# A change to a kernel

A Trainium2 kernel in raw Bass. Each change is traced through the code before it is run; then its result is given, and at the end why.

## The inputs

From the reference program:

~~~python
D_MODEL = 1024
BATCH = 1
SEQ = 1024
DEPTH = 2
PLE_DIM = 256
N_EVEN = (DEPTH + 1) // 2
N_ODD = DEPTH // 2
RMS_EPS = 1e-6
Q_BLOCK = 128
FOX_HEADS = 8
FOX_HEAD_DIM = 64
MLA_HEADS = 8
MLA_Q_LORA = 384
MLA_KV_LORA = 256
MLA_NOPE = 64
MLA_ROPE = 32
MLA_V = 64
ROPE_THETA = 10000.0
EVEN_SPLITS = (FOX_HEADS * FOX_HEAD_DIM, FOX_HEADS * FOX_HEAD_DIM, FOX_HEADS * FOX_HEAD_DIM,
               FOX_HEADS, MLA_Q_LORA, MLA_KV_LORA, MLA_ROPE)
EVEN_IN = sum(EVEN_SPLITS)
EVEN_MIX = FOX_HEADS * FOX_HEAD_DIM + MLA_HEADS * MLA_V
S5_CH = 512
S5_GROUP_CH = 16
S5_GROUPS = S5_CH // S5_GROUP_CH
S5_STATE = 64
GDN_HEADS = 4
GDN_HEAD_DIM = 128
GDN_W = GDN_HEADS * GDN_HEAD_DIM
GDN_CONV = 4
GDN_CHUNK = 64
ODD_SPLITS = (S5_CH, 3 * GDN_W, GDN_HEADS, GDN_HEADS, GDN_W)
ODD_IN = sum(ODD_SPLITS)
ODD_MIX = S5_CH + GDN_W
MOE_GROUPS = 4
MOE_PER_GROUP = 8
N_EXPERTS = MOE_GROUPS * MOE_PER_GROUP
MOE_TOP_K = 2
MOE_FF = 512
MOE_BLOCK = 128
~~~

The reference program's inputs, by name, type and shape:

~~~text
x: float32 [1, 1024, 1024]
p: float32 [2, 1, 1024, 256]
positions: int32 [1, 1024]
norm_mix: float32 [2, 1024]
norm_ffn: float32 [2, 1024]
ev_w_in: float32 [1, 1024, 2216]
fox_b_f: float32 [1, 8]
fox_q_norm: float32 [1, 64]
fox_k_norm: float32 [1, 64]
mla_q_a_norm: float32 [1, 384]
mla_w_q_up: float32 [1, 384, 768]
mla_kv_a_norm: float32 [1, 256]
mla_w_kv_up: float32 [1, 256, 1024]
mla_q_norm: float32 [1, 96]
mla_k_norm: float32 [1, 96]
ev_w_out: float32 [1, 1024, 1024]
od_w_in: float32 [1, 1024, 2568]
s5_a_re: float32 [1, 32, 64]
s5_a_im: float32 [1, 32, 64]
s5_b_re: float32 [1, 32, 64, 16]
s5_b_im: float32 [1, 32, 64, 16]
s5_c_re: float32 [1, 32, 16, 64]
s5_c_im: float32 [1, 32, 16, 64]
s5_d: float32 [1, 512]
s5_log_step: float32 [1, 32]
s5_w_glu: float32 [1, 512, 512]
s5_b_glu: float32 [1, 512]
gdn_conv_w: float32 [1, 4, 1536]
gdn_a_log: float32 [1, 4]
gdn_dt_bias: float32 [1, 4]
gdn_o_norm: float32 [1, 128]
od_w_out: float32 [1, 1024, 1024]
moe_w_group: float32 [2, 1024, 4]
moe_b_group: float32 [2, 4]
moe_w_expert: float32 [2, 1024, 32]
moe_b_expert: float32 [2, 32]
moe_w_gate: float32 [2, 32, 1024, 512]
moe_w_up: float32 [2, 32, 1024, 512]
moe_w_down: float32 [2, 32, 512, 1024]
ple_w_proj: float32 [2, 256, 1024]
ple_norm: float32 [2, 1024]
ple_w_gate: float32 [2, 1024, 1024]
ple_b_gate: float32 [2, 1024]
~~~

## The kernel

This version passes the check below. Parts that the changes do not touch are left out, as marked.

~~~python
from contextlib import ExitStack, contextmanager
import itertools
import math
import concourse.bass as bass
from concourse import mybir
F32 = mybir.dt.float32
BF16 = mybir.dt.bfloat16
I32 = mybir.dt.int32
U32 = mybir.dt.uint32
ALU = mybir.AluOpType
ACT = mybir.ActivationFunctionType
AX = mybir.AxisListType
P = 128
D = 1024
S = 1024
NT = S // P
KD = D // P
EPS = 1e-6
SLAB = 512
FOX_HEADS, FOX_HD = 8, 64
# ... lines 21 to 99 left out
def sbuf(nc, ctx, name, shape, dt=F32):
    return ctx.enter_context(nc.sbuf_tensor(f"{name}_{next(NUMBER)}", shape, dt))
def psum(nc, ctx, name, shape, dt=F32):
    return ctx.enter_context(nc.psum_tensor(f"{name}_{next(NUMBER)}", shape, dt))
def keep_busy(pe, c, bank, count):
    for _ in range(count):
        pe.matmul(bank[:, 0:P], c.ident[:], c.ident[:], start=True, stop=True)
# ... lines 107 to 133 left out
    half = MLA_ROPE // 2
# ... lines 135 to 146 left out
        self.rows, self.scale, self.q, self.k, self.v, self.out = rows, scale, q, k, v, out
def attention(nc, c, both, heads, pt, dv, xt, s5_t, loads):
# ... lines 149 to 151 left out
    HALF = NT // 2
# ... lines 153 to 158 left out
    with ExitStack() as ctx:
# ... lines 160 to 165 left out
        spread = sbuf(nc, ctx, "spread", [P, HALF, 2, dv])
        zeros = sbuf(nc, ctx, "zeros", [P, D])
        scores = [psum(nc, ctx, f"scores{u}", [P, 2 * SLAB]) for u in range(2)]
# ... lines 169 to 171 left out
        with stage(nc, "qk_turned", "qk_act", "qk_dve", "scored", "maxed", "exped", "low0_turned", "low1_turned",
# ... lines 173 to 212 left out
            def _(pe):
# ... lines 214 to 224 left out
                def score(n, u):
                    p, i = n // NT, n % NT
                    if i == 0:
                        pe.wait_ge(qk_act, 4 * (p + 1))
                        pe.wait_ge(qk_dve, 4 * (p + 1))
                    holder = n - 2 if 1 <= i < HALF else n - 1
                    if holder >= 0:
                        pe.wait_ge(exped, 2 * holder + u + 1)
                    for a in range((i + 4) // 4):
                        w = min(SLAB, (i + 1) * P - a * SLAB)
                        pe.matmul(bank(n, u)[:, a * SLAB:a * SLAB + w], qkt[0:kind(p).rows, p % 2, u, 0, i * P:(i + 1) * P],
                                  qkt[0:kind(p).rows, p % 2, u, 1, a * SLAB:a * SLAB + w], start=True, stop=False, skip_group_check=True)
                    pe.matmul(bank(n, u)[:, i * P:(i + 1) * P], c.ident16[:], c.causal16[:], start=False, stop=True,
                              skip_group_check=True).then_inc(scored, 1)
                def turn(n, u):
                    i = n % NT
                    pe.wait_ge(exped, 2 * n + u + 1)
                    if n:
                        pe.wait_ge(low_out[u], n)
                    for t in range(min(4, i + 1)):
                        last = pe.transpose(turn_low[u][:, t * P:(t + 1) * P], probs[:, u, n % 2, t * P:(t + 1) * P], c.ident[:])
                    last.then_inc(low_turned[u], 1)
                    if i >= HALF:
                        claim_high()
                        for t in range(4, i + 1):
                            last = pe.transpose(turn_high[:, (t - 4) * P:(t - 3) * P], probs[:, u, n % 2, t * P:(t + 1) * P], c.ident[:])
                        last.then_inc(high_turned[u], 1)
                        before_high.append((high_out[u], wide_steps(n) + 1))
                def mix(p, g):
# ... lines 254 to 261 left out
                    for k in range(blocks):
                        at = max(0, k - HALF * g) * P
                        for u in range(2):
                            last = pe.matmul(po[u * dv:(u + 1) * dv, at:SLAB], kind(p).v(head(p, u), k),
                                             pt[:, u, k + (0 if g else HALF), at:SLAB], start=(k == 0), stop=(k == blocks - 1),
                                             skip_group_check=True)
# ... lines 268 to 306 left out
            def _(act):
# ... lines 308 to 313 left out
                def exp(n, u):
# ... lines 315 to 322 left out
                    act.activation(probs[:, u, n % 2, 0:(i + 1) * P], bank(n, u), ACT.Exp, bias=nmax[:, n % 2, u:u + 1],
                                   accum_out=total[:, (n // NT) % 2, i, u:u + 1]).then_inc(exped, 1)
                def copy_low(n):
                    place, m = low(n, 1)
                    act.wait_ge(low_turned[1], n + 1)
                    act.activation(place, turn_low[1][:, 0:m * P].rearrange("p (k q) -> p k q", q=P), ACT.Copy).then_inc(low_out[1], 1)
                def copy_high(n):
                    place, m = high(n, 0)
# ... lines 331 to 358 left out
            def _(dve):
# ... lines 360 to 370 left out
                def copy_low(n):
                    place, m = low(n, 0)
                    dve.wait_ge(low_turned[0], n + 1)
                    dve.tensor_copy(place, turn_low[0][:, 0:m * P].rearrange("p (k q) -> p k q", q=P)).then_inc(low_out[0], 1)
                def copy_high(n):
                    place, m = high(n, 1)
# ... lines 377 to 429 left out
    step(dve.scalar_tensor_tensor(out=s, in0=s, scalar=2.0, in1=z, op0=ALU.mult, op1=ALU.mult))
# ... lines 431 to 437 left out
        step(dve.scalar_tensor_tensor(out=angle, in0=turns, scalar=-part, in1=angle, op0=ALU.mult, op1=ALU.add))
# ... lines 439 to 444 left out
    half = MLA_ROPE // 2
# ... lines 446 to 464 left out
def even_projections(nc, c, t, j, layer, h, xt, room, fq, fk, fv, queries, keys, values, selected, joint):
    A, B = FOX_HEADS + Q_LORA, KV_LORA + MLA_ROPE
# ... lines 467 to 476 left out
    normed = flat(keys)[:, 0:2 * D].rearrange("p (a n) -> p a n", a=2)
    gain_x, junk = flat(keys)[:, 2 * D:3 * D], flat(keys)[:, 3 * D:4 * D]
    half = MLA_ROPE // 2
    angle, turns, quarter = [flat(values)[:, D + a * NT * half:D + (a + 1) * NT * half].rearrange("p (t n) -> p t n", t=NT) for a in range(3)]
    w_fq, w_fk, w_fv = slab_place(h[:, 0:4]), slab_place(h[:, 4:8]), slab_place(h[:, 0:4])
    w_kv, kv_t = h[:, 4:6], h[:, 6:8]
    logits, c_q = raw_a[:, :, 0:FOX_HEADS], raw_a[:, :, FOX_HEADS:A]
# ... lines 484 to 487 left out
    scale = FOX_HD ** -0.5
    with scope(joint) as ctx:
# ... lines 490 to 497 left out
        bias = sbuf(nc, ctx, "bias", [P, FOX_HEADS])
        pos_i = sbuf(nc, ctx, "pos_i", [P, NT], I32)
        pos, inv = sbuf(nc, ctx, "pos", [P, NT]), sbuf(nc, ctx, "inv", [P, half])
        ms, rms, rstd = [sbuf(nc, ctx, n, [P, NT]) for n in ("ms", "rms", "rstd")]
# ... lines 502 to 508 left out
        turned = [psum(nc, ctx, f"turned{a}", [P, 2 * SLAB]) for a in range(2)]
        acc = psum(nc, ctx, "acc", [P, 4, SLAB])
# ... lines 511 to 516 left out
        with stage(nc, *names, joint=joint) as (block, sems):
# ... lines 518 to 544 left out
            def _(pe):
# ... lines 546 to 548 left out
                def product(n, xs, i, weights, k_of, cols, width):
                    claim(n)
                    for k in range(k_of):
                        last = pe.matmul(acc[:, n % 4, 0:width], xs[:, k, tile_of(i)], weights[:, k, cols], start=(k == 0), stop=(k == k_of - 1))
                    last.then_inc(e["products"], 1)
# ... lines 554 to 623 left out
            def _(act):
                def square(i):
                    act.wait_ge(e[f"x{i}_in"], 16)
                    if i:
                        act.wait_ge(e["squares"], i)
                    act.activation(junk, h[:, i, :], ACT.Square, accum_out=ms[:, i:i + 1]).then_inc(e["squares"], 1)
# ... lines 630 to 632 left out
                def copy(i):
                    act.wait_ge(e["turns"], i + 1)
                    act.activation(*xt_tile(i), ACT.Copy).then_inc(e["copied_even"], 1)
# ... lines 636 to 645 left out
                def square_kv(i):
                    act.activation(sq[:, 0:KV_LORA], c_kv[:, i, :], ACT.Square, accum_out=ms_kv[:, i:i + 1]).then_inc(e["kv_squares"], 1)
                    act.wait_ge(e["kv_squares"], i + 1)
                def copy_q(i):
                    act.wait_ge(e["q_turned"], i + 1)
                    act.activation(q_t[:, :, tile_of(i)], turned_q[i % 2].rearrange("p (k t) -> p k t", k=KQ), ACT.Copy).then_inc(e["q_copied"], 1)
# ... lines 652 to 657 left out
                act.dma_start(gain_x, row(t["norm_mix"][layer]).to_broadcast([P, D])).then_inc(e["gain_in"], 16)
# ... lines 659 to 703 left out
                for n in range(3 * NT):
                    a, i = n // NT, n % NT
                    place = (fq[:, i, :, 0:FOX_HD], fk[:, i, :, 0:FOX_HD], fv[:, i])[a]
# ... lines 707 to 716 left out
            def _(pool):
# ... lines 718 to 724 left out
                pool.memset(fq[:, :, :, FOX_HD], 1.0 / scale).then_inc(e["columns"], 1)
            @block.vector
            def _(dve):
# ... lines 728 to 730 left out
                def copy(i):
                    dve.wait_ge(e["turns"], i + 1)
                    dve.tensor_copy(*xt_tile(i)).then_inc(e["copied_odd"], 1)
                def mean_kv(g):
                    four = slice(4 * g, 4 * g + 4)
                    dve.wait_ge(e["kv_squares"], 4 * g + 4)
                    dve.tensor_scalar(ms_kv[:, four], ms_kv[:, four], 1.0 / KV_LORA, EPS, ALU.mult, ALU.add).then_inc(e["kv_means"], 1)
# ... lines 738 to 750 left out
                def head_mean(a, dim):
                    dve.tensor_scalar(head_ms[:, a], head_ms[:, a], 1.0 / dim, EPS, ALU.mult, ALU.add).then_inc(e["head_means"], 1)
# ... lines 753 to 763 left out
                def mean(i):
                    dve.wait_ge(e["squares"], i + 1)
                    dve.tensor_scalar(ms[:, i:i + 1], ms[:, i:i + 1], 1.0 / D, EPS, ALU.mult, ALU.add).then_inc(e["means"], 1)
                mean(0)
                for i in range(NT):
                    dve.wait_ge(e["roots"], i + 1)
                    step(dve.reciprocal(rstd[:, i:i + 1], rms[:, i:i + 1]))
                    if i >= 2:
                        dve.wait_ge(e["turns"], i - 1)
# ... lines 773 to 779 left out
                dve.tensor_scalar(ms_q[:], ms_q[:], 1.0 / Q_LORA, EPS, ALU.mult, ALU.add).then_inc(e["q_means"], 1)
# ... lines 781 to 826 left out
def even_mixer(nc, c, t, h, layer, r, xt, s5_t, after):
    j = layer // 2
    wide = NT * MLA_HEADS * (MLA_HD + MLA_V), NT * FOX_HEADS * FOX_ROWS, NT * FOX_HEADS * FOX_ROWS, NT * FOX_HEADS * FOX_HD, NT * MLA_HEADS * MLA_HD
    with ExitStack() as ctx:
        place = sbuf(nc, ctx, "place", [P, sum(wide)])
# ... lines 832 to 849 left out
        slabs = [x.rearrange("p t h d -> p (t h d)")[:, 0:KD * SLAB].rearrange("p (k n) -> p k n", k=KD) for x in (fv, fk)]
# ... lines 851 to 855 left out
        spare, gains = s5_t[:, 0, 0:D // 2], s5_t[:, 1]
# ... lines 857 to 866 left out
    c.ident, c.ones, c.upto, c.before, c.causal = [
        sbuf(nc, ctx, n, [P, P]) for n in ("ident", "ones", "upto", "before", "causal")]
# ... lines 869 to 878 left out
GROUPS, PER_GROUP, FF = 4, 8, 512
EXPERTS = GROUPS * PER_GROUP
REGION = S + P // 2
ROUTES = GROUPS + EXPERTS
# ... lines 883 to 909 left out
def weight_order(units):
    order = [(kind, q) for q in range(FIXED) for kind in range(3)]
    last = {}
# ... lines 913 to 921 left out
    for kind, q in order:
        place = min(free, key=free.get)
# ... lines 924 to 928 left out
        self.o, self.z, self.turned, self.squares = o, z, turned, squares
# ... lines 930 to 935 left out
def mixer_end(nc, c, t, layer, h, residual, columns, slabs, slab_loads, m, mt, spare, own_loads, r, ch, delta=None, gains=None):
    ranks, units = expert_units()
    caps = [slots_of_rank(rank) for rank in ranks]
    E = slice(0, EXPERTS)
    RANK = 2 * EXPERTS
    with ExitStack() as ctx:
        if gains is None:
            gains = sbuf(nc, ctx, "gains", [P, D])[:]
# ... lines 944 to 949 stand in the diff
                               for n in range(3)]
        rev, base, prio, index = [sbuf(nc, ctx, n, [P, EXPERTS]) for n in ("rev", "base", "prio", "index")]
# ... lines 952 to 954 left out
        bounds = sbuf(nc, ctx, "bounds", [P, NT])
        group_eq = sbuf(nc, ctx, "group_eq", [P, GROUPS])
# ... lines 957 to 964 stand in the diff
        starts, over, blocks = [gains[0:1, 6 * P + n * EXPERTS:6 * P + (n + 1) * EXPERTS] for n in range(3)]
        acc = psum(nc, ctx, "acc", [P, 2, SLAB])
        turned = psum(nc, ctx, "turned", [P, 2, SLAB])
        scores = psum(nc, ctx, "scores", [P, 2, SLAB])
# ... lines 969 to 975 stand in the diff
            residual_in = [z[f"residual{n}_in"] for n in range(4)]
            @block.sync
            def _(sp):
                with nc.allow_non_contiguous_dma(reason="router weights, short rows, column slabs"):
                    sp.dma_start(h[:, 0:2], residual.rearrange("(t p) d -> p t d", p=P)[:, 0:2]).then_inc(residual_in[0], 16)
                    for tile, view in slab_loads:
                        sp.dma_start(tile, view).then_inc(z["slabs_in"], 16)
                    for n in range(1, 4):
# ... lines 984 to 989 stand in the diff
                    sp.dma_start(bias[:, GROUPS:ROUTES], row(t["moe_b_expert"][layer]).to_broadcast([P, EXPERTS])).then_inc(z["router_in"], 16)
                for n, (tile, view) in enumerate(own_loads):
                    if n == 2:
                        sp.wait_ge(z["products"], 2 * NT)
# ... lines 994 to 1000 left out
            def _(pe):
                def turn_o(i):
                    pe.wait_ge(z["o_scaled"], i + 1)
                    if i:
                        pe.wait_ge(z["o_copied"], i)
# ... lines 1006 to 1039 stand in the diff
                    pe.matmul(out, c.before[:], both[:, i % 2, :], start=True, stop=False)
                    pe.matmul(out, c.ones[:], prefix[:, i % 2, :], start=False, stop=True).then_inc(z["ranked"], 1)
# ... lines 1042 to 1062 stand in the diff
                pe.matmul(acc[:, 0, EXPERTS:2 * EXPERTS], c.ones[:], prefix[:, NT % 2, :], start=True, stop=True).then_inc(z["ranked"], 1)
                keep_busy(pe, c, o_bank, 8)
                pe.wait_ge(z["sorted_at"], 1)
                pe.matmul(acc[0:1, 1, E], over_col[:], at, start=True, stop=True)
                pe.matmul(acc[0:1, 1, EXPERTS:2 * EXPERTS], index_col[:], at, start=True, stop=True).then_inc(z["tabled"], 1)
                pe.wait_ge(z["positions"], 1)
                pe.matmul(turned[E, 0, E], place_wide[:, E], c.ident[E, E], start=True, stop=True).then_inc(z["positions_turned"], 1)
                pe.matmul(turned[:, 1, E], cap_wide, c.ident[E, E], start=True, stop=True)
                pe.wait_ge(z["earlier_made"], 1)
                pe.matmul(turned[:, 1, EXPERTS:2 * EXPERTS], over_wide, earlier, start=True, stop=True).then_inc(z["spread_out"], 1)
                keep_busy(pe, c, o_bank, 10)
            @block.scalar
            def _(act):
# ... lines 1076 to 1078 left out
                def copy_o(i):
                    act.wait_ge(z["o_turned"], i + 1)
                    if i >= 2:
# ... lines 1082 to 1094 stand in the diff
                if delta is not None:
# ... lines 1096 to 1109 stand in the diff
            @block.vector
            def _(dve):
                step = Steps(dve, z["vec_steps"])
                def scale_o(i):
                    x, u = delta.o[:, i], i % 2
                    four = [P, GDN_HEADS, GDN_HD]
                    step(dve.tensor_tensor(delta.squares, x, x, ALU.mult))
                    step(dve.tensor_reduce(o_ms[:, u, :], delta.squares, AX.X, ALU.add))
                    dve.tensor_scalar(o_ms[:, u, :], o_ms[:, u, :], 1.0 / GDN_HD, EPS, ALU.mult, ALU.add).then_inc(z["o_means"], 1)
                    step(dve.tensor_tensor(x, x, delta.z[:, i, :].rearrange("p (h d) -> p h d", h=GDN_HEADS), ALU.mult))
                    dve.wait_ge(z["o_roots"], i + 1)
                    step(dve.reciprocal(o_rstd[:, u, :], o_rms[:, u, :]))
                    dve.tensor_tensor(x, x, o_rstd[:, u, :].unsqueeze(2).to_broadcast(four), ALU.mult).then_inc(z["o_scaled"], 1)
                def add(i, n):
                    half = slice(n * SLAB, (n + 1) * SLAB)
                    if n == 0 and i % 2 == 0:
# ... lines 1126 to 1142 stand in the diff
                def first_of(x, top, n, eq, out, minus=None):
                    step(dve.scalar_tensor_tensor(out=eq, in0=x, scalar=top, in1=rev[:, EXPERTS - n:EXPERTS], op0=ALU.is_equal, op1=ALU.mult))
                    step(dve.tensor_reduce(pick[:], eq, AX.X, ALU.max))
                    if minus is None:
                        step(dve.tensor_scalar(out, eq, pick[:], None, ALU.is_equal))
                    else:
                        step(dve.tensor_scalar(out, eq, pick[:], minus, ALU.is_equal, ALU.add))
# ... lines 1150 to 1156 stand in the diff
                    step(dve.scalar_tensor_tensor(out=masked[:].rearrange("p (g e) -> p g e", g=GROUPS),
                                                  in0=group_eq[:].unsqueeze(2).to_broadcast([P, GROUPS, PER_GROUP]), scalar=-NEG,
                                                  in1=expert.rearrange("p (g e) -> p g e", g=GROUPS), op0=ALU.mult, op1=ALU.add))
                    step(dve.tensor_reduce(top1[:, one], masked[:], AX.X, ALU.max))
                    first_of(masked[:], top1[:, one], EXPERTS, eq[:], ch.hot[:, i, 0, :])
                    step(dve.scalar_tensor_tensor(out=masked[:], in0=ch.hot[:, i, 0, :], scalar=2 * NEG, in1=masked[:], op0=ALU.mult, op1=ALU.add))
                    step(dve.tensor_reduce(top2[:, one], masked[:], AX.X, ALU.max))
                    first_of(masked[:], top2[:, one], EXPERTS, eq[:], ch.hot[:, i, 1, :])
                    dve.tensor_tensor(both[:, i % 2, :], ch.hot[:, i, 0, :], ch.hot[:, i, 1, :], ALU.add).then_inc(z["taken_two"], 1)
                    dve.wait_ge(z["taken_two"], i + 1)
# ... lines 1167 to 1169 left out
                    else:
                        ins.then_inc(z["counted"], 1)
                def place(i):
                    dve.wait_ge(z["ranked"], i + 1)
                    step(dve.tensor_tensor(ch.pos[:, i, :], scores[:, i % 2, RANK:RANK + EXPERTS], base[:], ALU.add))
                    step(dve.tensor_tensor(taken, ch.hot[:, i], ch.pos[:, i, :].unsqueeze(1).to_broadcast([P, 2, EXPERTS]), ALU.mult))
                    step(dve.tensor_reduce(dest[:], taken, AX.X, ALU.add))
                    dve.tensor_copy(r.slots[:, :, i], dest[:]).then_inc(z["placed"], 1)
                    dve.wait_ge(z["placed"], i + 1)
                if delta is not None:
# ... lines 1180 to 1184 left out
                dve.wait_ge(z["iota_done"], 5)
                for out, number in ((prio, index), (prio_col, index_col)):
                    step(dve.tensor_scalar(out[:], number[:], -1.0, float(FIXED), ALU.mult, ALU.add))
# ... lines 1188 to 1208 stand in the diff
                    return x[:].unsqueeze(2).to_broadcast([P, NT, n])
                step(dve.tensor_tensor(den[:], top2[:], top1[:], ALU.subtract))
                dve.tensor_tensor(g1[:], logits[:, :, 0:GROUPS], wide(gmax, GROUPS), ALU.subtract).then_inc(z["shifted"], 1)
                dve.wait_ge(z["ranked"], NT + 1)
                counts = acc[E, 0, 0:1]
                step(dve.scalar_tensor_tensor(out=key, in0=acc[E, 0, EXPERTS:2 * EXPERTS], scalar=float(EXPERTS), in1=prio[E, :],
                                              op0=ALU.mult, op1=ALU.add))
                step(dve.scalar_tensor_tensor(out=key_col, in0=counts.to_broadcast([EXPERTS, EXPERTS]), scalar=float(EXPERTS),
                                              in1=prio_col[:].to_broadcast([EXPERTS, EXPERTS]), op0=ALU.mult, op1=ALU.add))
                step(dve.tensor_tensor(above, key, key_col, ALU.is_gt))
                step(dve.tensor_reduce(rank[:], above, AX.X, ALU.add))
                step(dve.tensor_scalar(cap_col[:], rank[:], float(HEAVY), float(QUAD), ALU.is_lt, ALU.mult))
                step(dve.tensor_scalar(position[:], rank[:], float(FIXED), float(QUAD), ALU.is_lt, ALU.mult))
                step(dve.scalar_tensor_tensor(out=cap_col[:], in0=cap_col[:], scalar=float(2 * QUAD), in1=position[:], op0=ALU.add, op1=ALU.add))
                step(dve.tensor_tensor(over_col[:], counts, cap_col[:], ALU.subtract))
                step(dve.tensor_tensor(exceeds, over_col[:].to_broadcast([EXPERTS, NT]), bounds[E, :], ALU.is_gt))
                step(dve.tensor_reduce(over_col[:], exceeds, AX.X, ALU.add))
                dve.tensor_tensor(at, rank_at[E, :], rank[:].to_broadcast([EXPERTS, EXPERTS]), ALU.is_equal).then_inc(z["sorted_at"], 1)
# ... lines 1227 to 1231 left out
                dve.tensor_copy(place_wide, position[:].to_broadcast([EXPERTS, P])).then_inc(z["positions"], 1)
# ... lines 1233 to 1252 left out
            def _(pool):
                for out, pattern, start in ((rev, [[-1, EXPERTS]], EXPERTS), (index, [[1, EXPERTS]], 0), (base, [[REGION, EXPERTS]], 0)):
                    pool.iota(out[:], pattern=pattern, base=start, channel_multiplier=0,
                              allow_small_or_imprecise_dtypes=True).then_inc(z["iota_done"], 1)
                pool.iota(bounds[:], pattern=[[P, NT]], base=0, channel_multiplier=0,
                          allow_small_or_imprecise_dtypes=True).then_inc(z["iota_done"], 1)
# ... lines 1259 to 1264 stand in the diff
                            out=c.slots_in, out_offset=bass.IndirectOffsetOnAxis(ap=r.slots[:, k, i:i + 1].bitcast(U32), axis=0),
                            in_=m[:, i, :], in_offset=None).then_inc(c.scattered, 16)
# ... lines 1267 to 1273 left out
def overflow_blocks(nc, c, t, layer, r, ring, m, end, joint):
    views = expert_weights(t, layer)
    KF = FF // P
    turned, pg, pu, py, _ = end.banks
    first_done = end.done
    with scope(joint) as ctx:
# ... lines 1280 to 1285 left out
        with stage(nc, "loaded", "x_turned", "x_copied", "gated", "silued", "upped", "hidden", "h_turned",
# ... lines 1287 to 1342 left out
            def _(act):
                def body(q, j, x):
# ... lines 1345 to 1347 left out
                    act.activation(y, py[:], ACT.Copy).then_inc(y_ready, 1)
# ... lines 1349 to 1363 left out
def first_blocks(nc, c, t, layer, r, ch, ring, preloaded, place, joint):
# ... lines 1365 to 1371 left out
    with scope(joint) as ctx:
# ... lines 1373 to 1378 left out
        turned = psum(nc, ctx, "turned", [P, 2 * SLAB])
        pg, pu, ph = [psum(nc, ctx, n, [P, SLAB]) for n in ("pg", "pu", "ph")]
        py = psum(nc, ctx, "py", [P, 2 * SLAB])
        with stage(nc, *[f"tile{n}_in" for n in range(RING)], "x_turned", "x_copied", "gated", "silued", "upped", "hidden", "h_turned",
# ... lines 1383 to 1431 left out
            def _(pe):
                def turn(n):
                    if n < 2:
                        pe.wait_ge(c.first_in[n], 16 * (layer + 1))
                    else:
                        pe.wait_ge(x_in[n % 2], x_before[n % 2] + 16 * (arrivals[n] - arrivals[n % 2]))
                    if n:
                        pe.wait_ge(x_copied, n)
                    for k in range(KD):
                        last = pe.transpose(turned[:, k * P:(k + 1) * P], xb[:, n % 2].rearrange("t (p k) -> t k p", k=KD)[:, k, :], c.ident[:])
                    last.then_inc(x_turned, 1)
                def product(n, kind, out, lhs, ks, k_last, cols):
                    wide = min(x.rows & -x.rows for x in units[n])
                    pieces = [(x.q, slice(at, at + wide)) for x in units[n] for at in range(x.row, x.row + x.rows, wide)]
                    for k in ks:
                        for q, part in pieces:
                            last = pe.matmul(out[part], lhs[:, k, part], weights_of(kind, q)[:, k, cols], start=(k == 0), stop=(k == k_last),
                                             skip_group_check=True)
                    return last
# ... lines 1451 to 1459 left out
                def down(n):
                    wait_weights(pe, 2, n)
                    pe.wait_ge(h_copied, n + 1)
                    for half in range(2):
                        if n:
                            pe.wait_ge((y_act, y_dve)[half], n)
                        product(n, 2, py[:, half * SLAB:(half + 1) * SLAB], hidt, range(KF), KF - 1,
                                slice(half * SLAB, (half + 1) * SLAB)).then_inc(downed, 1)
                turn(0)
                for n in range(UNITS):
# ... lines 1470 to 1484 left out
                    product(n, 1, pu, xbt[:, n % 2], range(KD), KD - 1, slice(0, FF)).then_inc(upped, 1)
# ... lines 1486 to 1488 left out
            def _(act):
                def turned_out(n):
# ... lines 1491 to 1493 left out
                    act.activation(xbt[:, n % 2].rearrange("p k t -> p (k t)"), turned[:], ACT.Copy).then_inc(x_copied, 1)
                def y_half(n):
# ... lines 1496 to 1498 left out
                    act.activation(y[:, n % 2, 0:SLAB], py[:, 0:SLAB], ACT.Copy).then_inc(y_act, 1)
# ... lines 1500 to 1521 left out
            def _(dve):
# ... lines 1523 to 1527 left out
                def y_half(n):
# ... lines 1529 to 1531 left out
                    dve.tensor_copy(y[:, n % 2, SLAB:D], py[:, SLAB:D]).then_inc(y_dve, 1)
# ... lines 1533 to 1598 left out
        overflow_blocks(nc, c, t, layer, r, [ring[n] for n in kept], m, end, joint)
# ... lines 1600 to 1612 left out
        self.normed = m[:, 0:2]
        self.pin = m[:, 0:2].rearrange("p a d -> p (a d)").rearrange("p (t d) -> p t d", t=NT)
        self.gains, self.bias = m[:, 4], m[:, 5]
# ... lines 1616 to 1618 left out
        self.ms, self.rms, self.rstd, self.next_ms, self.next_rms, self.next_rstd = [
            sbuf(nc, joint.memory, n, [P, NT]) for n in ("ms", "rms", "rstd", "next_ms", "next_rms", "next_rstd")]
        turned, pg, pu, py, ph = end.banks
        self.turned = [turned, py]
        self.acc = [psum(nc, joint.memory, "acc", [P, SLAB]), pg, pu, ph]
# ... lines 1624 to 1646 left out
def layer_embedding(nc, c, t, h, layer, r, e, end, after, joint):
    KE = 256 // P
    out_dram, xt, next_gain, loads = after.out_dram, after.xt, after.next_gain, after.loads
    wp, wg, bias, gains, pt, normed, rows, proj, gate = e.wp, e.wg, e.bias, e.gains, e.pt, e.normed, e.rows, e.proj, e.gate
    ms, rms, rstd, next_ms, next_rms, next_rstd = e.ms, e.rms, e.rstd, e.next_ms, e.next_rms, e.next_rstd
    turned, acc, pin, next_normed, next_gains = e.turned, e.acc, e.pin, e.next_normed, e.next_gains
# ... lines 1653 to 1655 left out
    with stage(nc, "p_turned", "p_copied", "projected",
# ... lines 1657 to 1693 left out
        def _(pe):
# ... lines 1695 to 1699 left out
            def turn(i):
                pe.wait_ge(scaled, i + 1)
                if i == 1:
                    pe.wait_ge(end.y_act, end.units)
                    pe.wait_ge(end.y_dve, end.units)
                if i >= 2:
                    xt_copied(i - 2)
                if i >= 4 and next_gain is not None:
                    next_copied(i - 4)
                for k in range(KD):
                    last = pe.transpose(turned[i % 2][:, k * P:(k + 1) * P], normed[:, i % 2, k * P:(k + 1) * P], c.ident[:])
                last.then_inc(turns, 1)
# ... lines 1712 to 1766 left out
        def _(act):
# ... lines 1768 to 1770 left out
            def square(i):
                act.wait_ge(combined, i + 1)
                if i >= 2:
                    act.wait_ge(turns, i - 1)
                act.activation(normed[:, i % 2, :], h[:, i, :], ACT.Square, accum_out=ms[:, i:i + 1]).then_inc(squares, 1)
# ... lines 1776 to 1834 left out
        def _(dve):
# ... lines 1836 to 1845 left out
            def scale(i):
                dve.wait_ge(roots, i + 1)
                dve.reciprocal(rstd[:, i:i + 1], rms[:, i:i + 1]).then_inc(inverted, 1)
                dve.wait_ge(inverted, i + 1)
                if i == 0:
                    dve.wait_ge(e.gain_in, 16)
                dve.scalar_tensor_tensor(out=normed[:, i % 2, :], in0=h[:, i, :], scalar=rstd[:, i:i + 1],
                                         in1=gains, op0=ALU.mult, op1=ALU.mult).then_inc(scaled, 1)
# ... lines 1854 to 1864 left out
            def add(u):
                i, n = units[u]
                x = h[:, i, n * SLAB:(n + 1) * SLAB]
                part = proj[n][:, i, :]
                dve.wait_ge(gated, u + 1)
                dve.tensor_tensor(part, gate[:, u % 3, :], part, ALU.mult).then_inc(weighted, 1)
                dve.wait_ge(weighted, u + 1)
                dve.tensor_tensor(x, x, part, ALU.add).then_inc(added, 1)
# ... lines 1873 to 1935 left out
def complex_times(dve, step, out_re, out_im, a_re, a_im, b_re, b_im, tmp, conj=False, negated=False):
    sub, add = (ALU.add, ALU.subtract) if conj or negated else (ALU.subtract, ALU.add)
# ... lines 1938 to 1948 left out
        (lre, lim, dt, theta, quarter, turns, mag, mag8, a_re, a_im, n_re, den, g_re, g_im, u_re, u_im, w0, w1, w2, w3) = [
            sbuf(nc, ctx, f"s5v{n}", W) for n in range(20)]
# ... lines 1951 to 1954 left out
        turned = psum(nc, ctx, "turned", [P, 3, PAIRS])
# ... lines 1956 to 2061 left out
def s5_columns(nc, c, xt, w, gbz, u, early, middle, joint):
    half = (ODD_IN - OD_G) // 2
    places = ((early, 0, half, OD_G), (middle, 0, half, OD_G + half), (early, 1, S5_CH, OD_U))
    with scope(joint) as ctx:
        acc = psum(nc, ctx, "acc", [P, 4, SLAB])
        with stage(nc, "middle_in", "u_in", "products", "evacuated", joint=joint) as (block, (middle_in, u_in, made, evacuated)):
            def products(pe, first, last):
# ... lines 2069 to 2095 left out
def s5_chunks(nc, c, t, j, q, bpow, u, scratch):
# ... lines 2097 to 2099 left out
    with ExitStack() as ctx:
# ... lines 2101 to 2109 left out
        with stage(nc, *names) as (block, (b_turned, b_copied, multiplied, k_copied, spread, d_in, skip_ready, skipped, u_turned, u_copied,
# ... lines 2111 to 2114 left out
            def _(pe):
# ... lines 2116 to 2135 left out
                def within(n):
# ... lines 2137 to 2141 left out
                    for a in range(4):
                        g = group(n, a)
                        pe.matmul(pk[:, n % 2, a * P:(a + 1) * P], q.within[:, g, :], ut[:, g, :], start=(a == 0), stop=False,
                                  skip_group_check=True)
# ... lines 2146 to 2288 left out
def s5_glu(nc, c, t, j, y, hgt, sig, out_t, joint):
    KC = S5_CH // P
    with scope(joint) as ctx:
        w = sbuf(nc, ctx, "w", [P, KC, S5_CH])
        bias = sbuf(nc, ctx, "bias", [P, KC])
# ... lines 2294 to 2345 left out
GDN_HEADS, GDN_HD, GDN_CONV, GDN_CHUNK = 4, 128, 4, 64
GDN_W = GDN_HEADS * GDN_HD
OD_SPLITS = (S5_CH, 3 * GDN_W, GDN_HEADS, GDN_HEADS, GDN_W)
OD_U, OD_QKV, OD_G, OD_BETA, OD_Z, ODD_IN = [sum(OD_SPLITS[:n]) for n in range(6)]
ALL_HEADS = [P, GDN_HEADS, GDN_HD]
LEVELS = 6
def delta_inputs(nc, c, xt, w, conv_w, slabs, squares, qkv, sums, sums_out, joint):
    blocks = 3 * GDN_W // P
    PAD = GDN_CONV - 1
    NORMED = 2 * GDN_HEADS
# ... lines 2356 to 2361 left out
        ms, length = [sbuf(nc, ctx, n, [P, NORMED, NT]) for n in ("ms", "length")]
        acc = psum(nc, ctx, "acc", [P, 4, SLAB])
# ... lines 2364 to 2369 left out
            def place(m):
                return qkv[m // GDN_HEADS][:, :, m % GDN_HEADS, :]
# ... lines 2372 to 2380 left out
                def product(m, half):
                    n = 2 * m + half
                    if n >= 4:
                        pe.wait_ge(copied, n - 3)
                    for k in range(KD):
                        last = pe.matmul(acc[:, n % 4, :], slabs[m // 4 % 2][:, k, (m % 4) * P:(m % 4 + 1) * P],
                                         xt[:, k, half * SLAB:(half + 1) * SLAB], start=(k == 0), stop=(k == KD - 1))
                    last.then_inc(products, 1)
                def turn(m):
                    pe.wait_ge(activated, m + 1)
                    if m:
                        pe.wait_ge(to_tokens, m)
                    else:
                        pe.wait_ge(taps_out, 2)
                    for i in range(NT):
                        last = pe.transpose(tokens[:, i * P:(i + 1) * P], out[:, m % 3, i * P:(i + 1) * P], c.ident[:])
                    last.then_inc(turned, 1)
# ... lines 2398 to 2422 left out
                def copy(m):
                    act.wait_ge(turned, m + 1)
                    act.activation(place(m), tokens[:].rearrange("p (t d) -> p t d", t=NT), ACT.Copy).then_inc(to_tokens, 1)
# ... lines 2426 to 2460 left out
                def scale(m):
                    dve.wait_ge(roots, m + 1)
                    step(dve.reciprocal(length[:, m, :], length[:, m, :]))
                    step(dve.tensor_tensor(place(m), place(m), length[:, m, :].unsqueeze(2).to_broadcast([P, NT, GDN_HD]), ALU.mult))
# ... lines 2465 to 2511 left out
        bias = sbuf(nc, ctx, "bias", [P, GDN_HEADS])
# ... lines 2513 to 2553 left out
        spread, spread_beta, ke, kt = [scratch[:, 2 * a:2 * a + 2] for a in range(4)]
# ... lines 2555 to 2962 left out
        half = (ODD_IN - OD_G) // 2
# ... lines 2964 to 2982 left out
~~~

## The check

Each version is built for the chip and then run in the instruction-level simulator with its race detector on. The run must end, and the outputs must be finite and agree with the reference within bounds. A version can fail by a data race, a semaphore race, a deadlock, NaN or inf, wrong values, a read of memory that it has not written, or a refusal by the build. The simulator fills memory that was never written with NaN and refuses most reads of bytes that still belong to an earlier tile.

## Change 1, to the kernel above

~~~diff
--- before.py
+++ after.py
@@ -944,6 +944,8 @@
         w = sbuf(nc, ctx, "w", [P, KD, ROUTES])
         bias = sbuf(nc, ctx, "bias", [P, ROUTES])
         ms, rms, rstd = [sbuf(nc, ctx, n, [P, NT]) for n in ("ms", "rms", "rstd")]
+        half_ms = sbuf(nc, ctx, "half_ms", [P, NT, 2])
+        gain_col = sbuf(nc, ctx, "gain_col", [P, KD])
         o_ms, o_rms, o_rstd = [sbuf(nc, ctx, n, [P, 2, 4]) for n in ("o_ms", "o_rms", "o_rstd")]
         logits = spare[:, 0:NT * ROUTES].rearrange("p (t n) -> p t n", t=NT)
         taken, both, prefix = [spare[:, NT * ROUTES + 2 * n * EXPERTS:NT * ROUTES + 2 * (n + 1) * EXPERTS].rearrange("p (a e) -> p a e", a=2)
@@ -957,8 +959,8 @@
         pick = sbuf(nc, ctx, "pick", [P, 1])
         masked, eq = [sbuf(nc, ctx, n, [P, EXPERTS]) for n in ("masked", "eq")]
         dest = sbuf(nc, ctx, "dest", [P, 2])
-        prio_col, index_col, rank, cap_col, over_col, position = [
-            sbuf(nc, ctx, n, [EXPERTS, 1]) for n in ("prio_col", "index_col", "rank", "cap_col", "over_col", "position")]
+        cols = sbuf(nc, ctx, "cols", [EXPERTS, 6])
+        prio_col, index_col, rank, cap_col, over_col, position = [cols[:, n:n + 1] for n in range(6)]
         key, key_col, above, at, earlier, weighted = [gains[E, n * EXPERTS:(n + 1) * EXPERTS] for n in range(6)]
         cap_wide, over_wide, place_wide = [gains[E, n * P:(n + 1) * P] for n in (2, 3, 4)]
         exceeds = gains[E, 5 * P:5 * P + NT]
@@ -969,7 +971,7 @@
         o_bank = psum(nc, ctx, "o_bank", [P, SLAB])
         names = ("residual0_in", "residual1_in", "residual2_in", "residual3_in", "slabs_in", "router_in", "gain_in", "own_in", "iota_done",
                  "o_means", "o_roots", "o_scaled", "o_turned", "o_copied", "products", "added", "squares", "means",
-                 "roots", "scaled", "turns", "copied_act", "copied_dve", "scored", "taken_two", "ranked", "placed", "counted", "shifted",
+                 "roots", "rstd_made", "scaled", "router_scaled", "turns", "copied_act", "copied_dve", "scored", "taken_two", "ranked", "placed", "counted", "shifted",
                  "exped", "sorted_at", "tabled", "positions", "positions_turned", "earlier_made", "spread_out", "vec_steps")
         with stage(nc, *names) as (block, sems):
             z = dict(zip(names, sems))
@@ -984,6 +986,7 @@
                         two = slice(2 * n, 2 * n + 2)
                         sp.dma_start(h[:, two], residual.rearrange("(t p) d -> p t d", p=P)[:, two]).then_inc(residual_in[n], 16)
                     sp.dma_start(gains, row(t["norm_ffn"][layer]).to_broadcast([P, D])).then_inc(z["gain_in"], 16)
+                    sp.dma_start(gain_col[:], t["norm_ffn"][layer].rearrange("(k p) -> p k", p=P)).then_inc(z["router_in"], 16)
                     sp.dma_start(w[:, :, 0:GROUPS], t["moe_w_group"][layer].rearrange("(k p) n -> p k n", p=P)).then_inc(z["router_in"], 16)
                     sp.dma_start(w[:, :, GROUPS:ROUTES], t["moe_w_expert"][layer].rearrange("(k p) n -> p k n", p=P)).then_inc(z["router_in"], 16)
                     sp.dma_start(bias[:, 0:GROUPS], row(t["moe_b_group"][layer]).to_broadcast([P, GROUPS])).then_inc(z["router_in"], 16)
@@ -1006,34 +1009,34 @@
                     for k in range(GDN_HEADS):
                         last = pe.transpose(o_bank[:, k * P:(k + 1) * P], delta.o[:, i, k, :], c.ident[:])
                     last.then_inc(z["o_turned"], 1)
-                def product(i, n):
+                def product(i, n, ks):
+                    if i and ks[0] == 0:
+                        pe.wait_ge(z["added"], 2 * (i - 1) + n + 1)
+                    if i == 0 and n == 1 and ks[0] == 0 and slab_loads:
+                        pe.wait_ge(z["slabs_in"], 16 * len(slab_loads))
+                    if delta is not None and n == 0 and ks[0] == KD // 2:
+                        pe.wait_ge(z["o_copied"], i + 1)
+                    for k in ks:
+                        last = pe.matmul(acc[:, n, :], columns(k, i), slabs[n][:, k, :], start=(k == 0), stop=(k == KD - 1), skip_group_check=True)
+                    if ks[-1] == KD - 1:
+                        last.then_inc(z["products"], 1)
+                def turn(i, n):
+                    pe.wait_ge(z["added"], 2 * i + n + 1)
                     if i:
-                        pe.wait_ge(z["added"], 2 * (i - 1) + n + 1)
-                    if i == 0 and n == 1 and slab_loads:
-                        pe.wait_ge(z["slabs_in"], 16 * len(slab_loads))
-                    for k in range(KD):
-                        if delta is not None and n == 0 and k == KD // 2:
-                            pe.wait_ge(z["o_copied"], i + 1)
-                        last = pe.matmul(acc[:, n, :], columns(k, i), slabs[n][:, k, :], start=(k == 0), stop=(k == KD - 1))
-                    last.then_inc(z["products"], 1)
-                def turn(i):
-                    pe.wait_ge(z["scaled"], i + 1)
-                    if i:
-                        pe.wait_ge(z["copied_act"], i)
-                        pe.wait_ge(z["copied_dve"], i)
-                    for k in range(KD):
-                        last = pe.transpose(turned[:, k // 4, (k % 4) * P:(k % 4 + 1) * P], m[:, i, k * P:(k + 1) * P], c.ident[:])
+                        pe.wait_ge((z["copied_act"], z["copied_dve"])[n], i)
+                    for k in range(4 * n, 4 * n + 4):
+                        last = pe.transpose(turned[:, n, (k % 4) * P:(k % 4 + 1) * P], h[:, i, k * P:(k + 1) * P], c.ident[:])
                     last.then_inc(z["turns"], 1)
-                def score(i):
-                    if i == 0:
-                        pe.wait_ge(z["router_in"], 64)
-                    if i >= 2:
+                def score(i, n):
+                    if i == 0 and n == 0:
+                        pe.wait_ge(z["router_scaled"], 1)
+                    if i >= 2 and n == 0:
                         pe.wait_ge(z["placed"], i - 1)
-                    pe.wait_ge(z["copied_act"], i + 1)
-                    pe.wait_ge(z["copied_dve"], i + 1)
-                    for k in range(KD):
+                    pe.wait_ge((z["copied_act"], z["copied_dve"])[n], i + 1)
+                    for k in range(4 * n, 4 * n + 4):
                         last = pe.matmul(scores[:, i % 2, 0:ROUTES], mt[:, i % 2, k, :], w[:, k, :], start=(k == 0), stop=(k == KD - 1))
-                    last.then_inc(z["scored"], 1)
+                    if n == 1:
+                        last.then_inc(z["scored"], 1)
                 def rank_tokens(i):
                     pe.wait_ge(z["taken_two"], i + 1)
                     out = scores[:, i % 2, RANK:RANK + EXPERTS]
@@ -1042,21 +1045,26 @@
                 if delta is not None:
                     turn_o(0)
                 for i in range(NT):
-                    product(i, 0)
-                    if i >= 2:
-                        rank_tokens(i - 2)
+                    product(i, 0, range(0, 4))
                     if i:
-                        turn(i - 1)
-                    product(i, 1)
+                        turn(i - 1, 1)
+                    product(i, 0, range(4, KD))
+                    if i:
+                        score(i - 1, 0)
+                        score(i - 1, 1)
+                    product(i, 1, range(0, 4))
+                    turn(i, 0)
+                    product(i, 1, range(4, 6))
+                    if i:
+                        rank_tokens(i - 1)
+                    product(i, 1, range(6, KD))
                     if delta is not None and i + 1 < NT:
                         turn_o(i + 1)
-                    if i:
-                        score(i - 1)
-                keep_busy(pe, c, o_bank, 18)
-                rank_tokens(NT - 2)
-                turn(NT - 1)
-                score(NT - 1)
-                keep_busy(pe, c, o_bank, 14)
+                score(NT - 1, 0)
+                turn(NT - 1, 1)
+                keep_busy(pe, c, o_bank, 5)
+                score(NT - 1, 1)
+                keep_busy(pe, c, o_bank, 24)
                 rank_tokens(NT - 1)
                 pe.wait_ge(z["counted"], 1)
                 pe.matmul(acc[E, 0, 0:1], prefix[:, NT % 2, :], c.ones[:, 0:1], start=True, stop=True)
@@ -1082,13 +1090,14 @@
                         act.wait_ge(z["products"], 2 * (i - 1))
                     act.activation(delta.turned[:, i % 2], o_bank[:].rearrange("p (k n) -> p k n", k=GDN_HEADS), ACT.Copy).then_inc(z["o_copied"], 1)
                 def copy(i):
-                    act.wait_ge(z["turns"], i + 1)
+                    act.wait_ge(z["turns"], 2 * i + 1)
                     if i >= 2:
                         act.wait_ge(z["scored"], i - 1)
                     act.activation(mt[:, i % 2, 0:4, :], turned[:, 0, :].rearrange("p (k n) -> p k n", k=4), ACT.Copy).then_inc(z["copied_act"], 1)
-                def square(i):
-                    act.wait_ge(z["added"], 2 * i + 2)
-                    act.activation(m[:, i, :], h[:, i, :], ACT.Square, accum_out=ms[:, i:i + 1]).then_inc(z["squares"], 1)
+                def square(i, n):
+                    half = slice(n * SLAB, (n + 1) * SLAB)
+                    act.wait_ge(z["added"], 2 * i + n + 1)
+                    act.activation(m[:, i, half], h[:, i, half], ACT.Square, scale=1.0 / math.sqrt(D), accum_out=half_ms[:, i, n:n + 1]).then_inc(z["squares"], 1)
                 def root(i):
                     act.wait_ge(z["means"], i + 1)
                     act.activation(rms[:, i:i + 1], ms[:, i:i + 1], ACT.Sqrt).then_inc(z["roots"], 1)
@@ -1096,14 +1105,14 @@
                     root_o(0)
                     copy_o(0)
                 for i in range(NT):
-                    if i:
-                        copy(i - 1)
                     if delta is not None and i + 1 < NT:
                         root_o(i + 1)
+                    square(i, 0)
+                    copy(i)
+                    if delta is not None and i + 1 < NT:
                         copy_o(i + 1)
-                    square(i)
+                    square(i, 1)
                     root(i)
-                copy(NT - 1)
                 act.wait_ge(z["shifted"], 1)
                 act.activation(ch.groups[:], g1[:], ACT.Exp).then_inc(z["exped"], 1)
                 act.activation(ch.second[:], den[:], ACT.Exp).then_inc(z["exped"], 1)
@@ -1126,17 +1135,22 @@
                         dve.wait_ge(residual_in[i // 2], 16)
                     dve.wait_ge(z["products"], 2 * i + n + 1)
                     dve.tensor_tensor(h[:, i, half], h[:, i, half], acc[:, n, :], ALU.add).then_inc(z["added"], 1)
+                def spread(i):
+                    dve.wait_ge(z["squares"], 2 * i + 2)
+                    dve.tensor_scalar(ms[:, i:i + 1], half_ms[:, i, 0:1], half_ms[:, i, 1:2], EPS, ALU.add, ALU.add).then_inc(z["means"], 1)
+                    dve.wait_ge(z["roots"], i + 1)
+                    dve.reciprocal(rstd[:, i:i + 1], rms[:, i:i + 1]).then_inc(z["rstd_made"], 1)
+                    dve.wait_ge(z["rstd_made"], i + 1)
                 def scale(i):
-                    dve.wait_ge(z["squares"], i + 1)
-                    dve.tensor_scalar(ms[:, i:i + 1], ms[:, i:i + 1], 1.0 / D, EPS, ALU.mult, ALU.add).then_inc(z["means"], 1)
-                    dve.wait_ge(z["roots"], i + 1)
-                    step(dve.reciprocal(rstd[:, i:i + 1], rms[:, i:i + 1]))
                     if i == 0:
                         dve.wait_ge(z["gain_in"], 16)
                     dve.scalar_tensor_tensor(out=m[:, i, :], in0=h[:, i, :], scalar=rstd[:, i:i + 1], in1=gains[:],
                                              op0=ALU.mult, op1=ALU.mult).then_inc(z["scaled"], 1)
+                def scale_router():
+                    dve.wait_ge(z["router_in"], 80)
+                    dve.tensor_tensor(w[:], w[:], gain_col[:].unsqueeze(2).to_broadcast([P, KD, ROUTES]), ALU.mult).then_inc(z["router_scaled"], 1)
                 def copy(i):
-                    dve.wait_ge(z["turns"], i + 1)
+                    dve.wait_ge(z["turns"], 2 * i + 2)
                     if i >= 2:
                         dve.wait_ge(z["scored"], i - 1)
                     dve.tensor_copy(mt[:, i % 2, 4:8, :], turned[:, 1, :].rearrange("p (k n) -> p k n", k=4)).then_inc(z["copied_dve"], 1)
@@ -1150,7 +1164,8 @@
                 def choose(i):
                     one = slice(i, i + 1)
                     dve.wait_ge(z["scored"], i + 1)
-                    step(dve.tensor_tensor(logits[:, i, :], scores[:, i % 2, 0:ROUTES], bias[:], ALU.add))
+                    step(dve.scalar_tensor_tensor(out=logits[:, i, :], in0=scores[:, i % 2, 0:ROUTES], scalar=rstd[:, one], in1=bias[:],
+                                                  op0=ALU.mult, op1=ALU.add))
                     group, expert = logits[:, i, 0:GROUPS], logits[:, i, GROUPS:ROUTES]
                     step(dve.tensor_reduce(gmax[:, one], group, AX.X, ALU.max))
                     first_of(group, gmax[:, one], GROUPS, group_eq[:], group_eq[:], -1.0)
@@ -1188,21 +1203,20 @@
                     step(dve.tensor_scalar(out[:], out[:], 0.0, FIRST, ALU.max, ALU.mult))
                     step(dve.tensor_tensor(out[:], out[:], number[:], ALU.subtract))
                 for i in range(NT):
-                    add(i, 0)
-                    if i >= 2:
-                        place(i - 2)
-                    if i:
-                        copy(i - 1)
                     if delta is not None and i + 1 < NT:
                         scale_o(i + 1)
-                    add(i, 1)
-                    scale(i)
-                    if i == 1:
-                        dve.wait_ge(z["router_in"], 64)
+                    add(i, 0)
                     if i:
                         choose(i - 1)
-                copy(NT - 1)
-                place(NT - 2)
+                        place(i - 1)
+                    add(i, 1)
+                    if i < NT - 1:
+                        spread(i)
+                        scale(i)
+                    if i == 0:
+                        scale_router()
+                    copy(i)
+                spread(NT - 1)
                 choose(NT - 1)
                 place(NT - 1)
                 def wide(x, n):
@@ -1259,6 +1273,12 @@
                 pool.iota(index_col[:], pattern=[[0, 1]], base=0, channel_multiplier=1,
                           allow_small_or_imprecise_dtypes=True).then_inc(z["iota_done"], 1)
                 for i in range(NT):
+                    if i == NT - 1:
+                        pool.wait_ge(z["rstd_made"], NT)
+                        pool.tensor_scalar(m[:, i, :], h[:, i, :], rstd[:, i:i + 1], None, ALU.mult).then_inc(z["scaled"], 1)
+                        pool.wait_ge(z["scaled"], NT)
+                        pool.tensor_tensor(m[:, i, :], m[:, i, :], gains[:], ALU.mult).then_inc(z["scaled"], 1)
+                        pool.wait_ge(z["scaled"], NT + 1)
                     pool.wait_ge(z["placed"], i + 1)
                     for k in range(2):
                         pool.indirect_dma_start(
~~~

### Trace

1. The hunks, in order.
- Allocations: `half_ms` [P, NT, 2] and `gain_col` [P, KD] are new.
- Six [32, 1] tensors become column views of `cols` [32, 6].
- Semaphores `rstd_made` and `router_scaled` are new.
- Sync: one more DMA, `gain_col`, increments `router_in`.
- PE: `product` takes `ks`. `turn(i, n)` transposes raw `h` into bank n of `turned`. `score(i, n)` works by halves, and the loop and tail are reordered.
- ACT: `copy` waits on `2 * i + 1`, `square` is halved, and the loop is reordered.
- DVE: `spread`, `scale` and `scale_router` are split, `choose` multiplies by `rstd`, and the loop is reordered.
- Pool: for i = 7 it scales `m[:, 7]` itself, reading `h`, `rstd` and `gains`.

2. Space and views. `half_ms` adds 64 bytes and `gain_col` 32 bytes per partition, and six small tensors become one of 24 bytes. Growth is small. `prio_col[:]`, `over_col[:]` and the rest are now views sliced again, with the same [32, 1] shape. The matmul operands `over_col[:]` and `index_col[:]` keep partition start 0.

3. Router inputs. Five DMAs now increment `router_in`: `gain_col`, two into `w`, two into `bias`. The total is 80, and `dve.wait_ge(z["router_in"], 80)` needs all of them. `scale_router` runs on DVE at i = 0, before `copy(0)`. PE's first read of `w` is `score(0, 0)`, behind `router_scaled` >= 1. `bias` is read by `choose(0)`, later on DVE than the 80 wait. Algebra: w·gain on raw h, then times `rstd` in `choose`, equals the former logits.

4. `turns` by hand. PE order is turn(0,0), turn(0,1) in iteration 1, turn(1,0), and so on, ending with turn(7,0) in the loop and turn(7,1) in the tail. Turn(i,0) brings the count to 2i+1 and turn(i,1) to 2i+2, matching ACT's and DVE's waits. Overwriting bank 0 waits on `copied_act` >= i and bank 1 on `copied_dve` >= i. ACT therefore stays on bank 0 and DVE on bank 1, and PE enters neither early.

5. `mt` and `scores`. `score(i, 0)` waits on `copied_act` i+1 and `score(i, 1)` on `copied_dve` i+1. `copy(i)` on either engine waits on `scored` >= i-1 before reusing slot i % 2. `score(i, 0)` waits on `placed` >= i-1, so `place(i-2)` has left the bank. `rank_tokens(i)` waits on `taken_two` i+1, after `choose(i)` has read the scores. In the tail, score(7,0) leaves a group open while turn(7,1) writes `turned` and `keep_busy` writes `o_bank`. Those are other banks, so its bits survive.

6. Are the split product groups damaged? `product(i, 0)` and `product(i, 1)` use separate banks of `acc`. Only `k == 0` starts a group, and only the piece ending at 7 increments `products`. Each first piece waits for the matching earlier `added`.

7. Could the new order deadlock?
- Iteration 0: PE runs product(0,0), then product(0,1,0:4). Turn(0,0) waits on `added` 1, which DVE gives from `products` 1. DVE's add(0,1) needs `products` 2, which PE gives after that turn. ACT runs square(0,0), copy(0), copy_o(1) after turn_o(1), and square(0,1). DVE's spread(0) waits on `squares` 2, then `roots` 1. `copy(0)` on DVE needs `turns` 2, given by turn(0,1) in PE iteration 1, whose needs are `added` 2 and product(1,0,0:4). That piece waits on `added` 1.
- Iteration 1: scale_o(2) follows copy(0) on DVE. PE's product(1,0,4:8) needs `o_copied` 2, given by ACT in iteration 0. Score(0) then runs, choose(0) follows add(1,0), and rank_tokens(0) waits on `taken_two` 1. Place(0) then takes `ranked` 1, and product(1,1) completes for add(1,1).
- Iteration 4 repeats this pattern.
- Tail: score(7,0) needs `copied_act` 8, turn(7,1) needs `added` 16, copy(7) on DVE needs `turns` 16, and score(7,1) needs `copied_dve` 8. No cycle appears.

8. Statistics. Each half square writes its own `half_ms` column after `added` 2i+n+1. `spread(i)` waits on `squares` 2i+2, adds both halves and EPS, and `scale=1/sqrt(D)` supplies the mean. `rstd` is waited for through `rstd_made` before DVE uses it. `m[:, i]` is scratch for the squares until `scale`, which follows `spread` on DVE. Whether `m` shares bytes with what `columns(k, i)` reads is decided by lines left out.

9. Pool's semaphore counts. DVE's `scale` runs for i = 0..6, giving `scaled` 7. Pool's tensor_scalar makes 8, so `pool.wait_ge(z["scaled"], NT)` needs all eight increments. Its tensor_tensor makes 9, which the NT+1 wait needs. No other increment can stand in. Operands are all in SBUF, which Pool may access. `h[:, 7]` and `rstd[:, 7]` are final at `rstd_made` 8, and `spread(7)` had already waited for both squares of `m[:, 7]`.

10. Who touches `gains` while Pool reads it? Pool runs `pool.tensor_tensor(m[:, i, :], m[:, i, :], gains[:], ALU.mult)` over all 128 partitions and 1024 columns. The same bytes serve as sort scratch: `key, key_col, above, at, earlier, weighted = [gains[E, n * EXPERTS:(n + 1) * EXPERTS] ...]`. DVE writes `key` with `dve.scalar_tensor_tensor(out=key, in0=acc[E, 0, EXPERTS:2 * EXPERTS], ...)`. Formerly the last read of `gains` was DVE's own scale(7), so the engine's queue and the later steps kept it before that write.

11. Is there now a wait between them? After `spread(NT - 1)` DVE does choose(7), place(7), `den` and `g1`, then `dve.wait_ge(z["ranked"], NT + 1)`, then writes `key`. `ranked` comes from PE, whose chain goes through `taken_two` and `counted`, both DVE increments. Pool's only new increments are on `scaled`, and no printed DVE or PE line waits on `scaled` any more, since `turn` dropped its wait. Pool's two operations wait on `rstd_made` 8 and `scaled` 8, so they run beside DVE's choose(7) onward. The overview page of the Trainium skill says engines run in parallel and synchronise only through semaphores. The write to `gains[0:32, 0:32]` and the later ones to `key_col`, `above`, `at` and the wide columns are therefore unordered with Pool's read. `choose` has a few lines left out, but `scaled` could not have reached 9 in the old code, so an unchanged line could not hold the needed wait.

12. Does Pool's later order help? It waits on `placed` 8 only after its multiply and signals nothing back before DVE's write except `scaled`. DVE may well arrive later in time, since `choose` is a long chain, but that is timing and not an order.

13. Weighing. Counts, banks, PSUM groups and the deadlock traces close. The one fault is Pool's read of `gains` for tile 7 against DVE's reuse of `gains` as sort scratch. No wait orders the two, so a race detector should report it even where timing leaves the values correct. The forecast is a data race.

Verdict before the run: it fails with a data race (chance of passing: 8 in 100).

### Result

The version failed with a data race.

~~~text
RaceCondition: Single-core race (core 0)
WRITE(s5_t_15) without proper synchronization with prior op READ(s5_t_15) which is Pool instruction #47, but this WRITE is only synchronized with Pool instructions through #31.
Prior Instruction I-6837 :  PL TensorTensor wait:S[scaled_197]>=8 out=[dt.float32@place_16_set+7168:[[28800, 128], [1, 1024]]] in=[dt.float32@place_16_set+7168:[[28800, 128], [1, 1024]], dt.float32@s5_t_15_set+1024:[[4096, 128], [1, 1024]]] op=AluOpType.mult  update:S[scaled_197]++1
Current Instruction I-6717 : DVE TensorScalarPtr wait:S[ranked_204]>=9 out=[dt.float32@s5_t_15_set+1024:[[4096, 32], [1, 32]]] in=[dt.float32@acc_173_set+32:[[1024, 32], [1, 32]], 32, dt.float32@prio_157_set:[[32, 32], [1, 32]]] op0=AluOpType.mult reverse0=False op1=AluOpType.add reverse1=False apply_transpose=False is_tensor_scalar_addr=False is_scalar_tensor_tensor=True is_tensor_tensor_scan=False negate_second_output=False  update:S[vec_steps_215]++1
~~~

## Trying a fix

Steps 10 and 11 found it: Pool's `TensorTensor`, I-6837, reads `gains` (`s5_t_15`), and DVE's I-6717 writes `key` there after only `ranked` >= 9. The message places DVE's knowledge of Pool at #31, short of #47. DVE must wait for `scaled` NT + 1 before that first scratch write.

~~~diff
--- before.py
+++ after.py
@@ -1225,4 +1225,5 @@
                 dve.tensor_tensor(g1[:], logits[:, :, 0:GROUPS], wide(gmax, GROUPS), ALU.subtract).then_inc(z["shifted"], 1)
                 dve.wait_ge(z["ranked"], NT + 1)
+                dve.wait_ge(z["scaled"], NT + 1)
                 counts = acc[E, 0, 0:1]
                 step(dve.scalar_tensor_tensor(out=key, in0=acc[E, 0, EXPERTS:2 * EXPERTS], scalar=float(EXPERTS), in1=prio[E, :],
~~~

DVE's seven `scaled` increments and Pool's two make 9, so the wait needs Pool's multiply to complete, and it covers `key` and all later scratch in `gains`. Pool's multiply needs only `rstd_made` 8, `scaled` 8 and the `placed` counts of tiles 0 to 6, all given earlier by DVE, so no cycle appears. The remaining risk is a fault this one hid, likely in sharing of `m` with left-out storage. Chance of passing: 85 in 100.

The patched version passed the check.

The run confirms that this wait removes the reported race; the patched version was not run on a chip. The patch cures the fault and keeps the change. It gives up the overlap of the sort's scratch writes with Pool's multiply. Separate storage for `key` and the rest could keep it, but that was not run. The forecast's "all given earlier by DVE" is false for `scaled` 8: DVE gives seven, and Pool's `tensor_scalar` gives the eighth.

## Why change 1 failed

A buffer may be reused as scratch only when every read of its old contents is ordered before the new write. For a reader on another engine that order is a wait for the read's completion, made by the writing engine or passed on to it through other engines' waits. This rests on the overview page of the Trainium skill, by which engines run in parallel and synchronise only through semaphores.

Before the change DVE itself did `scale(7)`, and PE's `turn(7)` waited for `scaled` on the way to `ranked`.

A chip has the same hazard, since an early write would corrupt tile 7 of `m`; whether the timing lets it happen is not run.

The trace in hindsight. Step 11 decided it: it followed `ranked` back to DVE's own increments and found no printed DVE or PE wait on `scaled`. Its last argument holds too, since an unseen wait for 8 would not have covered the multiply, whose own increment is the ninth.

Step 8 left open whether `m` shares bytes with what `columns(k, i)` reads, on left-out lines; neither the message nor the passing run reports a fault there. The patched version passed with the printed halving, banks and waits of steps 3 to 8 unaltered, which fits their closing but settles nothing about a chip.

To carry over. When the last read of a buffer moves to another engine and the buffer is later reused as scratch, look for a wait that cannot pass before the moved read has completed, made by the scratch's writer or by an engine that the writer in turn waits for. Count the increments, since one that comes before the read on the same semaphore does not cover it.
